# Two-stream modulated transformer trunk with FFNs, retention and neighbourhood attention

A Trainium2 kernel in Tile, and a series of changes to it. Each change is traced through the code, then its result is given.

The kernel keeps two streams of 256 tokens, L and C, resident in SBUF as `h[L]` and `h[C]`, and runs two layers of FFN, mixer and FFN over them (the last mixer and the last FFN update L alone). Most operands of the large matmuls are split into an F32R high half and the F32R remainder, and `acc3` and `abreast` sum three products per term in PSUM. Weights pass through two `raw` buffers and three `whi`/`wlo` buffers under `load`, `prep`, `pump` and `retire`, while modulation columns are made block by block into `modT`. A Python-side time model (`now`, `ready`, `account`) decides where queued steps in `soon`, `later` and `due` are placed among the matmuls. The framework derives the waits for data from the tile accesses in code order, and each tag's buffer count bounds how many of its tiles are live.

## The inputs

The reference program's inputs, by name, type and shape:

~~~text
x: float32 [1, 256, 1024]
c: float32 [1, 1024]
ctx: float32 [1, 256, 1024]
c_ctx: float32 [1024]
w_mod: float32 [2, 1024, 9216]
b_mod: float32 [2, 9216]
norm_g: float32 [2, 3, 1024]
ffn_w_in: float32 [2, 2, 1024, 5632]
ffn_w_out: float32 [2, 2, 2816, 1024]
ret_w_in: float32 [1, 1024, 6144]
ret_w_out: float32 [1, 2048, 1024]
ret_gn_g: float32 [1, 2048]
ret_decay_f: float32 [1, 4]
ret_decay_b: float32 [1, 4]
nat_w_qkv: float32 [1, 1024, 3072]
nat_w_o: float32 [1, 1024, 1024]
nat_rpb: float32 [1, 16, 15, 31]
pool_w: float32 [0, 4, 256, 256]
pool_scale: float32 [0, 1024]
swa_w_qkv: float32 [0, 1024, 1536]
swa_w_o: float32 [0, 1024, 1024]
swa_sink: float32 [0, 16]
final_norm_g: float32 [1024]
~~~

## The kernel

This version passes the check below. Parts that the changes do not touch are left out, as marked.

~~~python
from contextlib import ExitStack
import numpy as np
import concourse.bass as bass
import concourse.tile as tile
from concourse import bass_utils, mybir
from concourse._compat import with_exitstack
F32 = mybir.dt.float32
F32R = mybir.dt.float32r
I32 = mybir.dt.int32
AF = mybir.ActivationFunctionType
ALU = mybir.AluOpType
PSUM = bass.MemoryType.PSUM
AX = mybir.AxisListType
P = 128
D = 1024
KC = D // P
S = 256
T2 = 2 * S
F = 2816
NHC = F // P
HALF = NHC // 2
EPS = 1e-6
WIDE = S + 2
ORDER = (0, 1, 4, 5, 2, 3, 6, 7)
L, C = 0, 1
H_RET = 4
BIG = 1e30
C_ID, C_ONE, C_SEL, C_MEAN = 0, 128, 256, 384
C_PAIR = 386
C_W = 388
T_COS, T_SIN, T_NAT = 0, 256, 768
def host_constants():
# ... lines 33 to 46 left out
    tab[:, T_NAT:T_NAT + S] = np.tile(np.where(inside, 0.0, BIG), (1, 4))
# ... lines 48 to 55 left out
def trunk(ctx, tc, a):
    nc = tc.nc
    cpool = ctx.enter_context(tc.tile_pool(name="cpool", bufs=1))
    wpool = ctx.enter_context(tc.tile_pool(name="wpool", bufs=3))
    slots = ctx.enter_context(tc.tile_pool(name="slots", bufs=24))
    tmp = ctx.enter_context(tc.tile_pool(name="tmp", bufs=4))
    tiny = ctx.enter_context(tc.tile_pool(name="tiny", bufs=4))
    ps_pair = ctx.enter_context(tc.tile_pool(name="ps_pair", bufs=2, space=PSUM))
    ps_one = ctx.enter_context(tc.tile_pool(name="ps_one", bufs=4, space=PSUM))
    uid = [0]
    def nm(s):
        uid[0] += 1
        return f"{s}_{uid[0]}"
    def slot(shape, dt=F32):
        t = slots.tile([P, 1024], dt, tag="slot", name=nm("slot"))
        dims = dict(zip("abc", shape[1:]))
        names = " ".join(dims)
        flat = t[:, :int(np.prod(shape[1:]))]
        return flat if len(dims) == 1 else flat.rearrange(f"p ({names}) -> p {names}", **dims)
    def slots2(shape, dt=F32R):
        return slot(shape, dt), slot(shape, dt)
    def tables():
        t = slot([P, 1024])
        nc.sync.dma_start(out=t, in_=a["tab"])
        return t
    def t512(dt=F32):
        return tmp.tile([P, 512], dt, tag="t512", name=nm("t512"), bufs=5)
    def t256():
        return tmp.tile([P, 256], F32, tag="t256", name=nm("t256"), bufs=5)
    def small(w):
        if w <= 8:
            return tiny.tile([P, 8], F32, tag="few", name=nm("few"), bufs=10)[:, :w]
        return tiny.tile([P, 32], F32, tag="small", name=nm("small"), bufs=4)[:, :w]
    def pair():
        return ps_pair.tile([P, 2, 512], F32, tag="pair", name=nm("pair"))
    def one():
        return ps_one.tile([P, 512], F32, tag="one", name=nm("one"))
    now = {"pe": 0.0, "dve": 0.0, "act": 0.0, "pool": 0.0, "dma": 0.0}
    ready = {}
    HOP = 0.2
    def key(ap):
        return ap.tensor.name
    def account(e, reads, writes, us):
        start = now[e]
        for ap in reads:
            t, by = ready.get(key(ap), (0.0, e))
            start = max(start, t + (HOP if by != e else 0.0))
        now[e] = start + us
        for ap in writes:
            ready[key(ap)] = (now[e], e)
    def ready_at(ap):
        return ready.get(key(ap), (0.0, None))[0] + HOP
    class Engine:
        def __init__(self, e, real, fixed, rate):
            self.e, self.real, self.fixed, self.rate = e, real, fixed, rate
# ... lines 111 to 120 left out
    V = Engine("dve", nc.vector, 0.06, 960.0)
    A_ = Engine("act", nc.scalar, 0.09, 1200.0)
    G_ = Engine("pool", nc.gpsimd, 0.13, 480.0)
    def dma(out, in_):
        nc.sync.dma_start(out=out, in_=in_)
        now["dma"] = max(now["dma"], now["pe"])
        account("dma", [], [out], out.shape[0] * int(np.prod(out.shape[1:])) * 4 / 340e3)
        ready[key(out)] = (now["dma"] + 2.0, "dma")
    con = cpool.tile([P, C_W], F32, name="con")
    sT = cpool.tile([P, KC, 4], F32, name="sT")
    vec = cpool.tile([P, 48 + 8 + 16], F32, name="vec")
    bmod = cpool.tile([P, 2, 72], F32, name="bmod")
    dec = cpool.tile([P, 8], F32, name="dec")
    modT = cpool.tile([P, 2, 2, 72], F32, name="modT")
    h = [cpool.tile([P, KC, S], F32, name=f"h{s}") for s in (L, C)]
    dma(out=sT, in_=a["cT"])
    A_.activation(out=sT, in_=sT, func=AF.Silu)
    ident = con[:, C_ID:C_ID + P]
    ones = con[:, C_ONE:C_ONE + P]
# ... lines 140 to 155 left out
        for f in range(2, 4):
            for hf in range(2):
                plan.extend(a["win"][f, hf * HALF + t] for t in range(HALF))
                plan.extend(a["wout"][f, hf, n] for n in range(KC))
            if f == 2:
                for g in range(4):
                    plan.extend([a["nq"][g], a["nk"][g], a["nv"][g]])
                plan.extend(a["no"][n] for n in range(4))
    plan_all()
    RAWS, SPLITS = 2, 3
    raws, split_tiles = [], []
    state = {"loaded": 0, "freed": 0, "split": 0, "retired": 0, "bg_at": 0.0, "hold": True, "sums": True, "inside": True, "lag": (0.0, 0.0), "tight": False}
    soon = []
    later = {L: [], C: [], "parts": [], None: []}
    due = []
    def free(e, slack=0.0):
        return now[e] <= now["pe"] + slack
    def advance():
        if state["inside"]:
            return
        state["inside"] = True
        go(later[L])
        while soon and not state["tight"] and soon[0][0] <= now["pe"] and ready_at(soon[0][5]) <= now["pe"] + 0.3 and free("dve", 0.5):
            soon.pop(0)[2]()
        go(later[C])
        if not later[C]:
            go(later["parts"])
        go(later[None])
        if due and due[0][0] <= now["pe"] and ready_at(due[0][1][3]) <= now["pe"] and state["sums"]:
            mod_sum(*due.pop(0)[1])
        if not state["hold"] and now["pe"] >= state["bg_at"] and free("dve", 0.2):
            state["bg_at"] = max(state["bg_at"], now["pe"] - 4 * BG_EVERY) + BG_EVERY
            next(bg, None)
        state["inside"] = False
    def go(q):
        while q and q[0][0] <= now["pe"] and (q[0][3] is None or ready_at(q[0][3]) <= now["pe"]) and free(q[0][5], q[0][4]):
            q.pop(0)[2]()
    def at(us, s, k, step, on=None, slack=100.0, e="dve"):
        later[s].append((now["pe"] + us, k, step, on, slack, e))
    def need(s, k):
        while any(x[1] <= k for x in later[s]):
            later[s].pop(0)[2]()
    def mm(out, lhsT, rhs, start, stop):
        nc.tensor.matmul(out, lhsT=lhsT, rhs=rhs, start=start, stop=stop)
        n = int(np.prod(rhs.shape[1:]))
        account("pe", [lhsT, rhs], [out], n / 2400.0 * (1 if rhs.dtype == F32R and n >= 256 else 4) + 0.0025)
        advance()
    def transpose(out, in_):
        nc.tensor.transpose(out=out, in_=in_, identity=ident)
        account("pe", [in_], [out], 0.109)
        advance()
    def load():
        src = plan[state["loaded"]]
        state["loaded"] += 1
        w = src.shape[1] * src.shape[2]
        t = wpool.tile([P, 2048], F32, tag="raw", name=nm("raw"), bufs=RAWS)
        dma(out=t[:, :w], in_=src.rearrange("p x y -> p (x y)"))
        raws.append((t, src.shape))
    def prep():
        raw, shape = raws.pop(0)
        tile_no = state["split"]
        state["split"] += 1
        w = shape[1] * shape[2]
        hi = wpool.tile([P, 2048], F32R, tag="whi", name=nm("whi"), bufs=SPLITS)
        lo = wpool.tile([P, 2048], F32R, tag="wlo", name=nm("wlo"), bufs=SPLITS)
        m = w // 2
        for i, c in enumerate((slice(0, m), slice(m, w))):
            def first(c=c):
                A_.copy(out=hi[:, c], in_=raw[:, c])
            def second(c=c, i=i):
                V.tensor_tensor(out=lo[:, c], in0=raw[:, c], in1=hi[:, c].bitcast(F32), op=ALU.subtract)
                if i == 1:
                    state["freed"] += 1
                    pump()
            soon.append((now["pe"] + state["lag"][0] + 0.3 + i, tile_no, first, 0, i, raw))
            soon.append((now["pe"] + state["lag"][1] + 1.5 + 1.2 * i, tile_no, second, 1, i, hi))
        soon.sort(key=lambda x: (x[1], x[3], x[4]))
        split_tiles.append((hi, lo, shape, tile_no))
    def pump():
        while True:
            if raws and state["split"] - state["retired"] < SPLITS:
                prep()
            elif state["loaded"] < len(plan) and state["loaded"] - state["freed"] < RAWS:
                load()
            else:
                return
    def force(tile_no, part, half=1, earlier=True):
        while True:
            wanted = [x for x in soon if x[1] < tile_no and earlier or x[1] == tile_no and x[3] <= part and x[4] <= half]
            if not wanted:
                return
            soon.remove(wanted[0])
            wanted[0][2]()
    def weight(lazy=False):
        while not split_tiles:
            soon.pop(0)[2]() if soon else pump()
        hi, lo, shape, tile_no = split_tiles.pop(0)
        if not lazy:
            force(tile_no, 1)
        n = shape[1] * shape[2]
        r = lambda t: t[:, :n].rearrange("p (k c) -> p k c", k=shape[1])
        return (r(hi), r(lo), tile_no) if lazy else (r(hi), r(lo))
    def retire(lag=(0.0, 0.0)):
        state["retired"] += 1
        state["lag"] = lag
        pump()
        state["lag"] = (0.0, 0.0)
    bg_list = [(0, b, (0, 1)) for b in range(4, 18)]
    bg_list += [(1, b, (0, 1) if b < 10 else (0,)) for b in range(18)]
    made = set()
    quarters = [(l, b, q) for l, b, _ in bg_list for q in range(4)]
    loaded = []
    def mod_load():
        if len(loaded) < len(quarters):
            l, b, q = quarters[len(loaded)]
            t = wpool.tile([P, 2, 512], F32, tag="mraw", name=nm("mraw"), bufs=2)
            dma(out=t, in_=a["wmod"][l, b, q // 2][:, 2 * (q % 2):2 * (q % 2) + 2, :])
            loaded.append(t)
    BG_EVERY = 2.2
    def bg_steps():
# ... lines 276 to 278 left out
        for l, blk, vecs in bg_list:
            accs = {v: cpool.tile([P, 512], F32, tag=f"acc{v}", name=nm("acc"), bufs=1) for v in vecs}
            for q in range(4):
                for k in range(2):
                    for v in vecs:
# ... lines 284 to 287 left out
                        else:
                            V.scalar_tensor_tensor(out=accs[v], in0=w, scalar=sc, in1=accs[v], op0=ALU.mult, op1=ALU.add)
                        yield
                n += 1
                mod_load()
            red = small(32).rearrange("p (v n) -> p v n", v=2)
            for v in vecs:
                tr = t512()
                V.transpose(out=tr, in_=accs[v])
                V.tensor_reduce(out=red[:, v, :], in_=tr.rearrange("p (n j) -> p n j", j=32), axis=AX.X, op=ALU.add)
                yield
            due.append((now["pe"] + 4.0, (l, blk, vecs, red)))
# ... lines 300 to 310 left out
    s_parts = cpool.tile([P, KC, 4], F32R, name="s_parts")
# ... lines 312 to 314 left out
    def start_loads(blk):
        for q in range(4):
            blocks[blk, q] = slot([P, 2, 512])
            dma(out=blocks[blk, q], in_=a["wmod"][0, blk, q // 2][:, 2 * (q % 2):2 * (q % 2) + 2, :])
    def high(blk, q):
        highs[blk, q] = slot([P, 2, 512], F32R)
        A_.copy(out=highs[blk, q], in_=blocks[blk, q])
    def low(e, blk, q):
        lows[blk, q] = slot([P, 2, 512], F32R)
        e.tensor_tensor(out=lows[blk, q], in0=blocks[blk, q], in1=highs[blk, q].bitcast(F32), op=ALU.subtract)
    def mod(blk, midway={}):
        ps = one()[0:4, :]
        for q in range(4):
            if q in midway:
                midway[q]()
            for k in range(2):
                kk = 2 * q + k
                ends = dict(start=kk == 0, stop=False), dict(start=False, stop=kk == KC - 1)
                if (blk, q) in highs:
                    mm(ps, lhsT=s_parts[:, kk, :], rhs=highs[blk, q][:, k, :], **ends[0])
                    mm(ps, lhsT=s_parts[:, kk, :], rhs=lows[blk, q][:, k, :], **ends[1])
                else:
                    mm(ps, lhsT=sT[:, kk, :], rhs=blocks[blk, q][:, k, :], start=kk == 0, stop=kk == KC - 1)
        return lambda: mod_end(blk, ps)
    def mod_end(blk, ps):
        row = t512()
        A_.copy(out=row[0:4, :], in_=ps)
        def turn():
            pt = one()
            for c in range(4):
                mm(pt[:, 2 * c:2 * c + 2], lhsT=row[0:4, c * P:(c + 1) * P], rhs=con[0:4, C_PAIR:C_PAIR + 2], start=True, stop=True)
            for v in range(2):
                V.tensor_tensor(out=modT[:, 0, v, 4 * blk:4 * blk + 4], in0=pt[:, v:8:2], in1=bmod[:, 0, 4 * blk:4 * blk + 4], op=ALU.add)
                made.add((0, v, blk))
        return turn
    def mcol(l, v, j, w, kk=slice(0, KC)):
        c0 = (j * 3 + w) * KC
        assert all((l, v, (c0 + k) // 4) in made for k in range(kk.start, kk.stop))
        return modT[:, l, v, c0 + kk.start:c0 + kk.stop]
    def gate(l, j, streams, factor):
        g = {}
        for s in streams:
            if factor == 1.0:
                g[s] = mcol(l, s, j, 2)
            else:
                g[s] = tiny.tile([P, KC], F32, tag="gate", name=nm("gate"), bufs=2)
                V.tensor_scalar(out=g[s], in0=mcol(l, s, j, 2), scalar1=factor, scalar2=None, op0=ALU.mult)
        return g
    sums = {}
    def square(s, k, brisk):
        if s not in sums:
            sums[s] = [t256(), 1]
            A_.activation(out=sums[s][0], in_=h[s][:, k, :], func=AF.Square)
            return
        sq = t256()
        A_.activation(out=sq, in_=h[s][:, k, :], func=AF.Square)
        acc, n = sums[s]
        sums[s][1] += 1
        if n == 1:
            step = lambda: V.scalar_tensor_tensor(out=acc, in0=sq, scalar=EPS * D / P, in1=acc, op0=ALU.add, op1=ALU.add)
        else:
            step = lambda: (G_ if n < (4 if brisk else KC - 1) else V).tensor_tensor(out=acc, in0=sq, in1=acc, op=ALU.add)
        at(1.4 if brisk else 0.6, s, -1, step)
    def rstd_rows(s):
        acc, _ = sums.pop(s)
        ps = one()
        for t in range(2):
            mm(ps[:, 2 * t:2 * t + 2], lhsT=acc[:, t * P:(t + 1) * P], rhs=con[:, C_MEAN:C_MEAN + 2], start=True, stop=True)
        return rsqrt(ps[:, 0:4:2], ps[:, 1:4:2])
    def first_squares(s, k):
        sq = t512()
        A_.activation(out=sq, in_=h[s][:, k:k + 2, :].rearrange("p k t -> p (k t)"), func=AF.Square)
        return sq
    def add_squares(e, acc, sq, eps=0.0):
        e.scalar_tensor_tensor(out=acc, in0=sq, scalar=eps * D / P / 2, in1=acc, op0=ALU.add, op1=ALU.add)
        return acc
    def first_rows(acc):
        ps = one()
        for t in range(2):
            for i in range(2):
                mm(ps[:, 2 * t:2 * t + 2], lhsT=acc[:, i * S + t * P:i * S + t * P + P], rhs=con[:, C_MEAN:C_MEAN + 2], start=i == 0, stop=i == 1)
        return ps[:, 0:4:2], ps[:, 1:4:2]
    def rsqrt(xh, xh2):
        n = xh.shape[1]
        y, t = small(n), small(n)
        V.tensor_scalar(out=y.bitcast(I32), in0=xh.bitcast(I32), scalar1=-0.5, scalar2=519526879.0, op0=ALU.mult, op1=ALU.add)
        V.tensor_tensor(out=t, in0=y, in1=y, op=ALU.mult)
        V.tensor_tensor(out=t, in0=t, in1=xh, op=ALU.mult)
        V.scalar_tensor_tensor(out=t, in0=t, scalar=5.0 / 3.0, in1=t, op0=ALU.add, op1=ALU.mult)
        V.scalar_tensor_tensor(out=y, in0=t, scalar=1.25, in1=y, op0=ALU.add, op1=ALU.mult)
        V.tensor_tensor(out=t, in0=y, in1=y, op=ALU.mult)
        V.tensor_tensor(out=t, in0=t, in1=xh2, op=ALU.mult)
        V.scalar_tensor_tensor(out=y, in0=t, scalar=1.5, in1=y, op0=ALU.add, op1=ALU.mult)
        return y
    def rstd_diag(y):
        dg = t256()
        for t in range(2):
            V.tensor_scalar(out=dg[:, t * P:(t + 1) * P], in0=ident, scalar1=y[:, t:t + 1], scalar2=1.5, op0=ALU.mult, op1=ALU.mult)
        return dg
    def rstd_cols(dg):
        bc = one()
        for t in range(2):
            mm(bc[:, t * P:(t + 1) * P], lhsT=ones, rhs=dg[:, t * P:(t + 1) * P], start=True, stop=True)
        return bc
    def norm_tiles():
        return [slots2([P, 2, 512]) for _ in range(4)]
    def normed(l, j, s, xt, bc, ks, spread=False):
        kk = slice(ks[0], ks[-1] + 1)
        for i, step in enumerate(norm_steps(l, j, s, xt, bc, ks, kk)):
            if spread:
                at(0.0, s, i - 1, step, bc, 0.6 if s == L else 0.4)
            else:
                step()
    def norm_steps(l, j, s, xt, bc, ks, kk):
        aa = tiny.tile([P, KC], F32, tag="scl", name=nm("scl"), bufs=2)
        V.scalar_tensor_tensor(out=aa[:, kk], in0=mcol(l, s, j, 1, kk), scalar=1.0, in1=ng[:, l, j, kk], op0=ALU.add, op1=ALU.mult)
        low = []
        def step(k):
            if k is not None:
                hi, lo = xt[k // 2]
                o = (slice(None), k % 2, slice(s * S, s * S + S))
                t = t256()
                bb = mcol(l, s, j, 0, slice(k, k + 1))
                V.scalar_tensor_tensor(out=t, in0=h[s][:, k, :], scalar=aa[:, k:k + 1], in1=bc[:, :S], op0=ALU.mult, op1=ALU.mult)
                A_.activation(out=hi[o], in_=t, func=AF.Identity, bias=bb, scale=1.0)
            if low:
                low.pop()()
            if k is not None:
                low.append(lambda: V.scalar_tensor_tensor(out=lo[o], in0=t, scalar=bb, in1=hi[o].bitcast(F32), op0=ALU.add, op1=ALU.subtract))
        return [lambda k=k: step(k) for k in list(ks) + [None]]
    class Raw:
        def __init__(self, l, j):
            self.xt = norm_tiles()
            self.scale = slot([P, S])
            self.known, self.then = False, []
            self.aa = tiny.tile([P, KC], F32, tag="scl", name=nm("scl"), bufs=2)
            V.scalar_tensor_tensor(out=self.aa, in0=mcol(l, L, j, 1), scalar=1.0, in1=ng[:, l, j], op0=ALU.add, op1=ALU.mult)
            bb = mcol(l, L, j, 0)
            for i, (hi, lo) in enumerate(self.xt):
                o = (slice(None), slice(None), slice(S, WIDE))
                src = bb[:, 2 * i:2 * i + 2].unsqueeze(2).broadcast_to([P, 2, WIDE - S])
                A_.copy(out=hi[o], in_=src)
                V.tensor_tensor(out=lo[o], in0=src, in1=hi[o].bitcast(F32), op=ALU.subtract)
        def chunk(self, k):
            hi, lo = (x[:, k % 2, 0:S] for x in self.xt[k // 2])
            src, a_ = h[L][:, k, :], self.aa[:, k:k + 1]
            A_.activation(out=hi, in_=src, func=AF.Copy, scale=a_)
            at(0.0, C, k, lambda: V.scalar_tensor_tensor(out=lo, in0=src, scalar=a_, in1=hi.bitcast(F32), op0=ALU.mult, op1=ALU.subtract), hi)
        def done(self, s):
            def rows():
                got.append(rstd_diag(rstd_rows(s)))
                at(0.0, s, -1, columns, got[0])
            def columns():
                bc = rstd_cols(got[0])
                A_.copy(out=self.scale, in_=bc[:, 0:S])
                state["tight"] = False
                self.known = True
                for step in self.then:
                    step()
            got = []
            at(0.0, s, -1, rows, sums[s][0])
        def when_known(self, step):
            if self.known:
                step()
            else:
                self.then.append(step)
    def split(out_hi, out_lo, src):
        A_.copy(out=out_hi, in_=src)
        V.tensor_tensor(out=out_lo, in0=src, in1=out_hi.bitcast(F32), op=ALU.subtract)
    def acc3(out, terms):
        n = len(terms)
        for i, (wh, wl, xh, xl) in enumerate(terms):
            mm(out, lhsT=wh, rhs=xh, start=i == 0, stop=False)
            mm(out, lhsT=wh, rhs=xl, start=False, stop=False)
            mm(out, lhsT=wl, rhs=xh, start=False, stop=i == n - 1)
    def acc3_steps(out, terms):
        n = len(terms)
        for i, term in enumerate(terms):
            acc3_part(out, [term], i == 0, i == n - 1)
            yield
    def acc3_part(out, terms, first, last):
        for i, (wh, wl, xh, xl) in enumerate(terms):
            mm(out, lhsT=wh, rhs=xh, start=first and i == 0, stop=False)
            mm(out, lhsT=wh, rhs=xl, start=False, stop=False)
            mm(out, lhsT=wl, rhs=xh, start=False, stop=last and i == len(terms) - 1)
    def abreast(xt, s, pairs, ks=range(KC), late=False):
        xc = cols((s,))
        need(s, ks[0])
        for _, w in pairs:
            force(w[2], 1, ks[-1] * 2 // KC, ks[-1] == KC - 1)
        for parts in ((0, 1), (2,)) if late else ((0, 1, 2),):
            for k in ks:
                need(s, k)
                for bank, (wh, wl, _) in pairs:
                    for b in range(2):
                        wc = slice(b * P, b * P + P)
                        xh, xl = xt[k // 2][0][:, k % 2, xc], xt[k // 2][1][:, k % 2, xc]
                        out = bank[:, b * S:b * S + S]
                        terms = (wh, xh), (wh, xl), (wl, xh)
                        for n in parts:
                            mm(out, lhsT=terms[n][0][:, k, wc], rhs=terms[n][1], start=k + b + n == 0, stop=k == KC - 1 and b == 1 and n == 2)
# ... lines 516 to 571 left out
    def xterms(xt, wh, wl, wc, xc):
        return [(wh[:, k, wc], wl[:, k, wc], xt[k // 2][0][:, k % 2, xc], xt[k // 2][1][:, k % 2, xc]) for k in range(KC)]
    def cols(ss):
        return slice(ss[0] * S, ss[0] * S + S * len(ss))
    def ffn(l, i, xt, streams, g, done, ahead=None, raw=None, between=None, third=(16.0, 16.0)):
        every = cols(streams)
        wide = slice(0, WIDE) if raw else every
        def gated_raw(t):
# ... lines 580 to 582 left out
            def first():
                V.tensor_copy(out=b_, in_=ps[:, :, S])
                V.tensor_tensor(out=u.rearrange("p (b t) -> p b t", b=2), in0=ps[:, :, 0:S],
                                in1=raw.scale.unsqueeze(1).broadcast_to([P, 2, S]), op=ALU.mult)
                A_.activation(out=si, in_=u[:, 0:S], func=AF.Silu, bias=b_[:, 0:1], scale=1.0)
            def second():
                V.scalar_tensor_tensor(out=gg, in0=u[:, S:T2], scalar=b_[:, 1:2], in1=si, op0=ALU.add, op1=ALU.mult)
                A_.copy(out=hi, in_=gg)
            def third():
                V.tensor_tensor(out=lo, in0=gg, in1=hi.bitcast(F32), op=ALU.subtract)
            for step, on in ((first, ps), (second, si), (third, hi)):
                at(0.0, L, t, step, on)
        def gated_part(dst, xc, a_, b_):
            si, gg = t512(), t512()
            shape = lambda x: x if len(a_.shape) == 2 else x.rearrange("p (s t) -> p s t", t=S)
            A_.activation(out=shape(si[:, xc]), in_=a_, func=AF.Silu)
            V.tensor_tensor(out=shape(gg[:, xc]), in0=b_, in1=shape(si[:, xc]), op=ALU.mult)
            split(dst[:, 0, xc], dst[:, 1, xc], gg[:, xc])
# ... lines 601 to 639 left out
            def finish(n, ps, ss):
                for s in ss:
                    residual(s, n, ps[:, s * S:s * S + S], g[s], hf == 1)
                if raw and hf == 1:
                    emit(n)
# ... lines 645 to 678 left out
    def emit(n):
# ... lines 680 to 682 left out
        V.tensor_scalar(out=t, in0=h[L][:, n, :], scalar1=vec[:, 48 + n:49 + n], scalar2=1.5, op0=ALU.mult, op1=ALU.mult)
        def turn():
            for c in range(2):
                transpose(out_ps[c][:, n // 4, (n % 4) * P:(n % 4) * P + P], t[:, c * P:(c + 1) * P])
        at(0.0, None, -1, turn, t)
    def residual(s, n, ps, g, last=False):
        V.scalar_tensor_tensor(out=h[s][:, n, :], in0=ps, scalar=g[:, n:n + 1], in1=h[s][:, n, :], op0=ALU.mult, op1=ALU.add)
        if last:
            square(s, n, False)
# ... lines 692 to 709 left out
    def masks(hd, lg):
# ... lines 711 to 720 left out
        t2 = t512()
        A_.activation(out=r(t2), in_=et[1][:, 0], func=AF.Exp, scale=lg[:, hd:hd + 1])
        A_.activation(out=r(u), in_=et[1][:, 1], func=AF.Exp, scale=lg[:, 4 + hd:5 + hd])
        V.tensor_tensor(out=m[:, :, 0:S], in0=r(t2), in1=r(u), op=ALU.add)
        return m
    def retention(xt, g, done, tab, m, lg):
        cosb = tab[:, T_COS:T_COS + S].unsqueeze(1).broadcast_to([P, 2, S])
        sinb = tab[:, T_SIN:T_SIN + 2 * S].rearrange("p (d t) -> p d t", d=2)
        def rope(q, ps):
            ta, tb = t512(), t512()
            ta3 = ta.rearrange("p (d t) -> p d t", d=2)
            tb3 = tb.rearrange("p (d t) -> p d t", d=2)
            V.tensor_tensor(out=ta3, in0=ps, in1=cosb, op=ALU.mult)
            V.tensor_tensor(out=tb3, in0=ps[:, ::-1, :], in1=sinb, op=ALU.mult)
            V.tensor_tensor(out=ta3, in0=ta3, in1=tb3, op=ALU.add)
            split(q[0][:, :, 0:S], q[1][:, :, 0:S], ta3)
        def proj_qk(first):
            out = [slots2([P, 2, 512]), slots2([P, 2, 512])]
            if first:
                state["hold"] = True
                ws = [weight(True), weight(True)]
                pss = [pair(), pair()]
                def made_(i):
                    q, p3 = out[i], pss[i].rearrange("p s (d t) -> p s d t", d=2)
                    split(q[0][:, :, S:T2], q[1][:, :, S:T2], p3[:, C])
                    rope(q, p3[:, L])
# ... lines 747 to 749 left out
                for q in out:
                    wh, wl = weight()
                    ps = pair()
                    for d in range(2):
                        acc3(ps[:, d, :], xterms(xt, wh, wl, slice(d * P, d * P + P), slice(0, T2)))
                    retire()
                    split(q[0][:, :, S:T2], q[1][:, :, S:T2], ps[:, :, S:T2])
                    rope(q, ps[:, :, 0:S])
            return out
        def proj_v(first):
            v = [slots2([P, 2, 512]) for _ in range(2)]
            if first:
                ps = [one() for _ in range(4)]
            else:
                pp = [pair(), pair()]
                ps = [pp[t // 2][:, t % 2, :] for t in range(4)]
            for kh in range(2):
                wh, wl = weight()
                for t in range(4):
                    o = ps[t]
                    for k in range(4):
                        xh = xt[2 * kh + k // 2][0][:, k % 2, t * P:(t + 1) * P]
                        xl = xt[2 * kh + k // 2][1][:, k % 2, t * P:(t + 1) * P]
                        mm(o, lhsT=xh, rhs=wh[:, k, :], start=kh == 0 and k == 0, stop=False)
                        mm(o, lhsT=xh, rhs=wl[:, k, :], start=False, stop=False)
                        mm(o, lhsT=xl, rhs=wh[:, k, :], start=False, stop=kh == 1 and k == 3)
                    if kh == 1 and first:
                        split(v[t // 2][0][:, t % 2, :], v[t // 2][1][:, t % 2, :], o)
                    elif kh == 1 and t % 2 == 1:
                        split(*v[t // 2], pp[t // 2])
                retire()
            return v
        def scores(q, k, m):
            ac = slots2([P, 2, 512])
            al = slot([P, 2, 2, S], F32R)
            for jc in (2, 3, 0, 1):
                ctxk = jc >= 2
                w = T2 if ctxk else S
                key = slice(jc * P, jc * P + P)
                ps = one()
                acc3(ps[:, :w], [(k[0][:, d, key], k[1][:, d, key], q[0][:, d, :w], q[1][:, d, :w]) for d in range(2)])
                t = t512()
                mk = m[:, jc - 2, :] if ctxk else m[:, jc, S:T2]
                V.scalar_tensor_tensor(out=t[:, :w], in0=ps[:, :w], scalar=1.0 / 16.0, in1=mk, op0=ALU.mult, op1=ALU.mult)
                dst = [ac[0][:, jc - 2, :], ac[1][:, jc - 2, :]] if ctxk else [al[:, 0, jc, :], al[:, 1, jc, :]]
                split(*dst, t[:, :w])
            return ac, al
        def proj_g(sg, halves, w):
            ps = pair()
            for d in halves:
                acc3(ps[:, d, :], xterms(xt, *w, slice(d * P, d * P + P), slice(0, T2)))
                if d == 1:
                    retire()
            A_.activation(out=sg[:, halves[0]:halves[-1] + 1, :], in_=ps[:, halves[0]:halves[-1] + 1, :], func=AF.Silu)
        def apply(ac, al, v):
            st = small(24).rearrange("p (t s) -> p t s", t=4)
# ... lines 806 to 808 left out
            for t in (2, 3, 0, 1):
                o = one()
                pss.append((t, o))
                qs = slice(t * P, t * P + P)
                terms = [(ac[0][:, c, qs], ac[1][:, c, qs], v[1][0][:, c, :], v[1][1][:, c, :]) for c in range(2)]
# ... lines 814 to 817 left out
                V.bn_aggr(out=mv[:, t, :], in_=st[:, t, :])
            V.tensor_scalar(out=xh, in0=mv[:, :, 1], scalar1=EPS, scalar2=-0.5, op0=ALU.add, op1=ALU.mult)
            V.tensor_scalar(out=xh2, in0=xh, scalar1=2.25, scalar2=None, op0=ALU.mult)
            y = rsqrt(xh, xh2)
# ... lines 822 to 847 left out
            def terms(n, xc, ks=range(4)):
                wh, wl = ws[n // 4]
                nc_ = slice((n % 4) * P, (n % 4) * P + P)
                return [(wh[:, k, nc_], wl[:, k, nc_], z2[k // 2][0][:, k % 2, xc], z2[k // 2][1][:, k % 2, xc]) for k in ks]
# ... lines 852 to 902 left out
    def neighbourhood(xt, g, tab):
# ... lines 904 to 908 left out
        LANES = (slice(0, 64), slice(64, P))
# ... lines 910 to 931 left out
        def k_parts(g4, kt, ps, c):
            for e, o in enumerate(LANES):
                part(3 * g4 + 1, lambda e=e, o=o: A_.copy(out=kt[e][o, :, c], in_=ps[o]), ps, "act")
            for e, o in enumerate(LANES):
                part(3 * g4 + 1, lambda e=e, o=o: V.tensor_tensor(out=kt[e][LANES[1 - e], :, c], in0=ps[o], in1=kt[e][o, :, c].bitcast(F32), op=ALU.subtract), kt[e])
        def part(no, step, on, e="dve"):
            at(0.0, "parts", no, step, on, 0.8, e)
        def room(no):
            need("parts", no - 2)
            return pair()
# ... lines 942 to 958 left out
        def proj_v(g4):
            w = weight()
            vt = slots2([P, 4, S])
            ps = room(3 * g4 + 2)
            for t in range(4):
                yield from v_tile(ps[:, t // 2, (t % 2) * S:(t % 2) * S + S], w, t)
            retire()
            for b in range(2):
                v_parts(g4, vt[b], ps[:, b, :])
            proj[g4]["v"] = vt
        def v_parts(g4, vt, ps):
            quarters = vt.rearrange("p a (q c) -> p a q c", q=4)
            hi, lo = quarters[:, :, 0::3, :], quarters[:, :, 1:3, :]
            src = ps.rearrange("p (a q c) -> p a q c", a=4, q=2)
            part(3 * g4 + 2, lambda: A_.copy(out=hi, in_=src), ps, "act")
            part(3 * g4 + 2, lambda: V.tensor_tensor(out=lo, in0=src, in1=hi.bitcast(F32), op=ALU.subtract), vt)
# ... lines 975 to 1001 left out
        def drain(steps):
            for _ in steps:
                pass
# ... lines 1005 to 1012 left out
        def weigh(i, hd, qc, b3, qt, kt):
# ... lines 1014 to 1022 left out
            def normalise():
                V.reciprocal(out=sm, in_=sm)
                V.tensor_scalar(out=t, in0=t, scalar1=sm, scalar2=None, op0=ALU.mult)
            at(0.0, None, i, lambda: A_.activation(out=t, in_=t, func=AF.Exp, bias=mn, scale=-1.0, accum_out=sm), mn)
            at(0.0, None, i, normalise, sm)
            return t
        def turn(qc, t, pt):
            ps = one()
            for c in range(4):
                transpose(ps[:, c * P:(c + 1) * P], t[:, c * P:(c + 1) * P])
            qo = slice(qc * P, qc * P + P)
            split(pt[0][:, :, qo], pt[1][:, :, qo], ps.rearrange("p (c t) -> p c t", c=4))
# ... lines 1035 to 1053 left out
        WAIT = "a head is to be mixed first"
# ... lines 1055 to 1095 left out
        def fill(on):
            start = now["pe"]
            while ready_at(on) > now["pe"] + 0.1 and next(rest, WAIT) is not WAIT:
                pass
            left[0] -= now["pe"] - start
        def until(g4, what):
            start = now["pe"]
            while what not in proj.get(g4, {}):
                next(rest)
            left[0] -= now["pe"] - start
        DEEP, AHEAD, RESERVE, SHARE = 2, 1, 2, 0.95
        units = [(hd, qc) for hd in range(16) for qc in range(2)]
        need(None, -1)
        for i in range(len(units) + DEEP):
            if i < len(units):
                hd, qc = units[i]
                if qc == 0 and hd + 1 < 16:
                    bias[hd + 1] = biases(hd + 1)
                until(units[min(i + AHEAD, len(units) - 1)][0] // 4, "k")
                need("parts", hd // 4 * 3 + 1)
                tiles[i] = weigh(i, hd, qc, bias[hd], proj[hd // 4]["q"], proj[hd // 4]["k"])
            if i >= DEEP:
                hd, qc = units[i - DEEP]
                if qc == 0:
                    pts[hd] = slots2([P, 4, S])
                need(None, i - DEEP)
                need("parts", 2)
                turn(qc, tiles.pop(i - DEEP), pts[hd])
            more = len(units) + DEEP + RESERVE - i
            portion(SHARE / more)
            if i >= DEEP and qc == 1:
                until(units[min(i - DEEP + AHEAD + 1, len(units) - 1)][0] // 4, "v")
                mix(hd, pts.pop(hd), proj[hd // 4]["v"])
            portion((1.0 - SHARE) / more)
        drain(rest)
        need(L, 15)
        raw.append(Raw(1, 2))
        A_.activation(out=small(2), in_=sT[:, 0, 0:2], func=AF.Silu)
        state["tight"] = True
        drain(project_out(3, (1,)))
        raw[0].done(L)
        return raw[0]
    BOTH = (L, C)
    start_loads(0)
    for t, name in ((dec, "dec"), (con, "con"), (bmod, "bmod")):
        dma(out=t, in_=a[name])
    dma(out=h[L], in_=a["x0"][L])
    start_loads(2)
    dma(out=vec, in_=a["vec"])
    load()
    dma(out=h[C], in_=a["x0"][C])
    load()
    start_loads(1)
    start_loads(3)
    lg = decay_logs()
    A_.activation(out=small(4), in_=sT[:, 0, :], func=AF.Silu)
    rows, diag, scale = {}, {}, {}
    def diagonal(s):
        diag[s] = rstd_diag(rsqrt(*rows[s]))
    def columns(s):
        scale[s] = rstd_cols(diag[s])
    end = mod(0)
    sums_l = first_squares(L, 0)
    for k in range(2, KC, 2):
        add_squares(V, sums_l, first_squares(L, k), EPS if k == 2 else 0.0)
    def early():
        rows[L] = first_rows(sums_l)
        turn = end()
        for q in (2, 3):
            high(2, q)
            low(V, 2, q)
        diagonal(L)
        turn()
    end_2 = mod(2, {2: early})
    turn_2 = end_2()
    columns(L)
    turn_2()
    pump()
    xt = norm_tiles()
    force(0, 0, 0)
    sums_c = []
    for i, step in enumerate(norm_steps(0, 0, L, xt, scale[L], range(4), slice(0, 4))):
        step()
        if i >= 2:
            sums_c.append(first_squares(C, 2 * len(sums_c)))
    sums_c.append(first_squares(C, 6))
    force(0, 1, 0)
    def between(banks, ws):
        half = lambda i, s, ks=range(4): abreast(xt, s, [(banks[i][s], ws[i])], ks, True)
        half(0, L)
        add_squares(V, sums_c[0], sums_c[1])
        add_squares(V, sums_c[2], sums_c[3])
        add_squares(V, sums_c[0], sums_c[2], EPS)
        half(1, L)
        rows[C] = first_rows(sums_c[0])
        diagonal(C)
        for q in range(2):
            high(1, q)
        columns(C)
        for i, step in enumerate(norm_steps(0, 0, C, xt, scale[C], range(4), slice(0, 4))):
            step()
            if i >= 2:
                low(V, 1, i - 2)
                if i < 4:
                    high(1, i)
        half(0, C)
        low(V, 1, 3)
        for q in range(4):
            high(3, q)
            low(V, 3, q)
        turn_1 = mod(1)()
        force(1, 1)
        turn_3 = mod(3)()
        turn_1()
        half(1, C, range(1))
        turn_3()
        half(1, C, range(1, 4))
        for s in BOTH:
            normed(0, 0, s, xt, scale[s], range(4, KC))
        state["inside"] = False
    def chain(l, j):
        box = []
        def done(s):
            got = []
            def apply():
                if not box:
                    box.extend(norm_tiles())
                normed(l, j, s, box, rstd_cols(got[0]), range(KC), True)
                state["tight"] = False
            def rows():
                got.append(rstd_diag(rstd_rows(s)))
                at(0.0, s, -1, apply, got[0])
            at(0.0, s, -1, rows, sums[s][0], 0.05 if s == C else 100.0)
        return box, done
    for l in range(2):
        box, done = chain(l, 1)
        mixer = []
        ahead = (lambda: mixer.extend([tables(), masks(0, lg), lg])) if l == 0 else (lambda: mixer.append(tables()))
        ffn(l, 0, xt, BOTH, GateLater(lambda l=l: gate(l, 0, BOTH, 0.5)), done, ahead, between=between if l == 0 else None, third=(16.0, 16.0) if l == 0 else (6.0, 6.0))
        xt = box
        if l == 0:
            box, done = chain(l, 2)
            retention(xt, GateLater(lambda: gate(0, 1, BOTH, 1.0)), done, *mixer)
        else:
            raw = neighbourhood(xt, GateLater(lambda: gate(1, 1, (L,), 1.0)), *mixer)
        if l == 0:
            xt = box
            box, done = chain(1, 0)
            ffn(l, 1, xt, BOTH, GateLater(lambda: gate(0, 2, BOTH, 0.5)), done)
            xt = box
        else:
            ffn(l, 1, raw.xt, (L,), GateLater(lambda: gate(1, 2, (L,), 0.5)), lambda s: None, raw=raw)
    need(L, KC)
    need(None, KC)
    y = rstd_rows(L)
    for i in range(2):
        for t in range(2):
            o, src = slot([P, 512]), out_ps[t][:, i, :]
            if t == 0:
                A_.activation(out=o, in_=src, func=AF.Copy, scale=y[:, t:t + 1])
            else:
                V.tensor_scalar(out=o, in0=src, scalar1=y[:, t:t + 1], scalar2=None, op0=ALU.mult)
            nc.sync.dma_start(out=a["out"][t * P:(t + 1) * P, i * 512:(i + 1) * 512], in_=o)
class GateLater(dict):
    def __init__(self, make):
        super().__init__()
        self.make = make
    def __missing__(self, s):
        self.update(self.make())
        return self[s]
def host_layout(i):
    f = lambda n: np.asarray(i[n], np.float32)
    c_ = np.ascontiguousarray
    kt = lambda w: w.reshape(KC, P, -1)
    out = {}
    feat = lambda v: v.reshape(-1, P).T
    xs = np.stack([f("x")[0], f("ctx")[0]])
    out["x0"] = c_(xs.transpose(0, 2, 1).reshape(2, KC, P, S).transpose(0, 2, 1, 3))
    cT = np.zeros((P, KC, 4), np.float32)
    cT[:, :, 0:2] = np.stack([f("c")[0], f("c_ctx")]).reshape(2, KC, P).transpose(2, 1, 0)
# ... lines 1276 to 1295 left out
def kernel(**inputs):
# ... lines 1297 to 1299 left out
    aps = {n: nc.dram_tensor(f"in_{n}", v.shape, mybir.dt.from_np(v.dtype), kind="ExternalInput").ap() for n, v in arrays.items()}
    aps["out"] = nc.dram_tensor("out_y", (S, D), F32, kind="ExternalOutput").ap()
# ... lines 1302 to 1308 left out
~~~

## The check

Each version is built for the chip and then run in the instruction-level simulator with its race detector on. The run must end, and the outputs must be finite and agree with the reference within bounds. A version can fail by a data race (a PSUM bank conflict among them), a semaphore race, a deadlock, NaN or inf, wrong values, a read of memory that it has not written, or a refusal by the build. The simulator fills memory that was never written with NaN and refuses most reads of bytes that still belong to an earlier tile. Tile gives a tile its slot at its first write; tiles of one tag take their slots in the order in which the code first writes them, while other ready work may be reordered; a deadlock over slots is found when the kernel is built.

## Change 1, to the kernel above

~~~diff
--- before.py
+++ after.py
@@ -165,6 +165,7 @@
     RAWS, SPLITS = 2, 3
     raws, split_tiles = [], []
     state = {"loaded": 0, "freed": 0, "split": 0, "retired": 0, "bg_at": 0.0, "hold": True, "sums": True, "inside": True, "lag": (0.0, 0.0), "tight": False}
+    state["low"] = V
     soon = []
     later = {L: [], C: [], "parts": [], None: []}
     due = []
@@ -223,7 +224,7 @@
             def first(c=c):
                 A_.copy(out=hi[:, c], in_=raw[:, c])
             def second(c=c, i=i):
-                V.tensor_tensor(out=lo[:, c], in0=raw[:, c], in1=hi[:, c].bitcast(F32), op=ALU.subtract)
+                state["low"].tensor_tensor(out=lo[:, c], in0=raw[:, c], in1=hi[:, c].bitcast(F32), op=ALU.subtract)
                 if i == 1:
                     state["freed"] += 1
                     pump()
@@ -381,12 +382,18 @@
         for t in range(2):
             mm(ps[:, 2 * t:2 * t + 2], lhsT=acc[:, t * P:(t + 1) * P], rhs=con[:, C_MEAN:C_MEAN + 2], start=True, stop=True)
         return rsqrt(ps[:, 0:4:2], ps[:, 1:4:2])
-    def first_squares(s, k):
-        sq = t512()
-        A_.activation(out=sq, in_=h[s][:, k:k + 2, :].rearrange("p k t -> p (k t)"), func=AF.Square)
+    def first_squares(s, k, pool=False):
+        sq, x = t512(), h[s][:, k:k + 2, :].rearrange("p k t -> p (k t)")
+        if pool:
+            G_.tensor_tensor(out=sq, in0=x, in1=x, op=ALU.mult)
+        else:
+            A_.activation(out=sq, in_=x, func=AF.Square)
         return sq
     def add_squares(e, acc, sq, eps=0.0):
-        e.scalar_tensor_tensor(out=acc, in0=sq, scalar=eps * D / P / 2, in1=acc, op0=ALU.add, op1=ALU.add)
+        if e is G_:
+            e.tensor_tensor(out=acc, in0=sq, in1=acc, op=ALU.add)
+        else:
+            e.scalar_tensor_tensor(out=acc, in0=sq, scalar=eps * D / P / 2, in1=acc, op0=ALU.add, op1=ALU.add)
         return acc
     def first_rows(acc):
         ps = one()
@@ -1142,8 +1149,8 @@
     dma(out=h[L], in_=a["x0"][L])
     start_loads(2)
     dma(out=vec, in_=a["vec"])
+    dma(out=h[C], in_=a["x0"][C])
     load()
-    dma(out=h[C], in_=a["x0"][C])
     load()
     start_loads(1)
     start_loads(3)
@@ -1160,56 +1167,52 @@
         add_squares(V, sums_l, first_squares(L, k), EPS if k == 2 else 0.0)
     def early():
         rows[L] = first_rows(sums_l)
-        turn = end()
+        diagonal(L)
+        end()()
         for q in (2, 3):
             high(2, q)
             low(V, 2, q)
-        diagonal(L)
-        turn()
-    end_2 = mod(2, {2: early})
-    turn_2 = end_2()
-    columns(L)
-    turn_2()
+    end_2 = mod(2, {1: early, 3: lambda: columns(L)})
+    sums_c = [first_squares(C, k, k >= 4) for k in range(0, KC, 2)]
+    add_squares(V, sums_c[0], sums_c[1])
+    add_squares(G_, sums_c[2], sums_c[3])
+    end_2()()
     pump()
     xt = norm_tiles()
-    force(0, 0, 0)
-    sums_c = []
+    state["low"] = G_
+    force(0, 1, 0)
     for i, step in enumerate(norm_steps(0, 0, L, xt, scale[L], range(4), slice(0, 4))):
         step()
-        if i >= 2:
-            sums_c.append(first_squares(C, 2 * len(sums_c)))
-    sums_c.append(first_squares(C, 6))
-    force(0, 1, 0)
+        if i == 2:
+            force(1, 1, 0, False)
     def between(banks, ws):
         half = lambda i, s, ks=range(4): abreast(xt, s, [(banks[i][s], ws[i])], ks, True)
         half(0, L)
-        add_squares(V, sums_c[0], sums_c[1])
-        add_squares(V, sums_c[2], sums_c[3])
-        add_squares(V, sums_c[0], sums_c[2], EPS)
+        rows[C] = first_rows(add_squares(V, sums_c[0], sums_c[2], EPS))
+        for q in range(4):
+            high(1, q)
+            low(V if q < 2 else G_, 1, q)
+        diagonal(C)
+        high(3, 0)
+        low(G_, 3, 0)
         half(1, L)
-        rows[C] = first_rows(sums_c[0])
-        diagonal(C)
-        for q in range(2):
-            high(1, q)
         columns(C)
-        for i, step in enumerate(norm_steps(0, 0, C, xt, scale[C], range(4), slice(0, 4))):
-            step()
-            if i >= 2:
-                low(V, 1, i - 2)
-                if i < 4:
-                    high(1, i)
+        end = mod(1)
+        normed(0, 0, C, xt, scale[C], range(4))
+        high(3, 1)
+        turn = end()
+        high(3, 2)
+        high(3, 3)
+        for q in range(1, 4):
+            low(V, 3, q)
+        state["low"] = V
+        force(1, 1)
         half(0, C)
-        low(V, 1, 3)
-        for q in range(4):
-            high(3, q)
-            low(V, 3, q)
-        turn_1 = mod(1)()
-        force(1, 1)
-        turn_3 = mod(3)()
-        turn_1()
-        half(1, C, range(1))
-        turn_3()
-        half(1, C, range(1, 4))
+        turn()
+        turn = mod(3)()
+        half(1, C, range(2))
+        turn()
+        half(1, C, range(2, 4))
         for s in BOTH:
             normed(0, 0, s, xt, scale[s], range(4, KC))
         state["inside"] = False
~~~

The change moves some opening squares, sums and low-half subtractions to GpSimd and reorders the first modulation blocks, norms and matmuls. Two things are to be checked: whether each `slot` that `high` and `low` take for blocks 1 and 3 is released by work issued ahead of it, and whether the five `t512` buffers hold all of `sums_c` beside the rows of `mod_end`.

The tag "slot" has 24 buffers. `start_loads` writes 16 tiles, `early` writes 4 for block 2, and the L norm writes both halves of `xt[0]` and `xt[1]`, which makes 24. Blocks 1 and 3 then take 8 tiles each, so 16 releases are needed. `mod(0)` and `mod(2)`, issued earlier, end the use of block 0's 4 tiles, block 2's 4 and its 4 highs and lows. The last four are block 1's raw tiles, read by `high(1, q)` and `low(V if q < 2 else G_, 1, q)` ahead of `high(3, 0)`. Every release therefore stands ahead of its taker.

The `t512` order is four L squares, block 0's `row`, four `sums_c`, block 2's `row`. `add_squares` and `first_rows(sums_l)` have read all L squares before `sums_c` starts, so `row` plus `sums_c` is five. `end()()` has issued that row's readers before block 2's `row`. Rows for blocks 1 and 3 follow `first_rows` on `sums_c[0]`. The folds [0]+[1], [2]+[3], [0]+[2] count each square once.

Verdict: it passes the check.

Result: the version passed the check.

## Change 2, on top of change 1

This one passes the check and is taken as given; a later change starts from it.

~~~diff
--- before.py
+++ after.py
@@ -211,9 +211,9 @@
         w = src.shape[1] * src.shape[2]
         t = wpool.tile([P, 2048], F32, tag="raw", name=nm("raw"), bufs=RAWS)
         dma(out=t[:, :w], in_=src.rearrange("p x y -> p (x y)"))
-        raws.append((t, src.shape))
+        raws.append((t, src.shape, src))
     def prep():
-        raw, shape = raws.pop(0)
+        raw, shape, src = raws.pop(0)
         tile_no = state["split"]
         state["split"] += 1
         w = shape[1] * shape[2]
@@ -224,12 +224,16 @@
             def first(c=c):
                 A_.copy(out=hi[:, c], in_=raw[:, c])
             def second(c=c, i=i):
-                state["low"].tensor_tensor(out=lo[:, c], in0=raw[:, c], in1=hi[:, c].bitcast(F32), op=ALU.subtract)
+                A_.activation(out=lo[:, c], in_=hi[:, c].bitcast(F32), func=AF.Copy, scale=-1.0)
+                nc.gpsimd.dma_start(out=lo[:, c], in_=src.rearrange("p x y -> p (x y)")[:, c].bitcast(F32R), accum_op=ALU.add)
+                now["dma"] = max(now["dma"], now["act"])
+                account("dma", [], [lo], P * m * 4 / 340e3)
+                ready[key(lo)] = (now["dma"] + 3.0, "dma")
                 if i == 1:
                     state["freed"] += 1
                     pump()
             soon.append((now["pe"] + state["lag"][0] + 0.3 + i, tile_no, first, 0, i, raw))
-            soon.append((now["pe"] + state["lag"][1] + 1.5 + 1.2 * i, tile_no, second, 1, i, hi))
+            soon.append((now["pe"] + state["lag"][0] + 1.2 + i, tile_no, second, 1, i, hi))
         soon.sort(key=lambda x: (x[1], x[3], x[4]))
         split_tiles.append((hi, lo, shape, tile_no))
     def pump():
@@ -766,6 +770,7 @@
         def proj_v(first):
             v = [slots2([P, 2, 512]) for _ in range(2)]
             if first:
+                state["sums"] = False
                 ps = [one() for _ in range(4)]
             else:
                 pp = [pair(), pair()]
@@ -785,6 +790,7 @@
                     elif kh == 1 and t % 2 == 1:
                         split(*v[t // 2], pp[t // 2])
                 retire()
+            state["sums"] = True
             return v
         def scores(q, k, m):
             ac = slots2([P, 2, 512])
~~~

## Change 3, on top of change 2

~~~diff
--- before.py
+++ after.py
@@ -224,11 +224,7 @@
             def first(c=c):
                 A_.copy(out=hi[:, c], in_=raw[:, c])
             def second(c=c, i=i):
-                A_.activation(out=lo[:, c], in_=hi[:, c].bitcast(F32), func=AF.Copy, scale=-1.0)
-                nc.gpsimd.dma_start(out=lo[:, c], in_=src.rearrange("p x y -> p (x y)")[:, c].bitcast(F32R), accum_op=ALU.add)
-                now["dma"] = max(now["dma"], now["act"])
-                account("dma", [], [lo], P * m * 4 / 340e3)
-                ready[key(lo)] = (now["dma"] + 3.0, "dma")
+                V.tensor_tensor(out=lo[:, c], in0=raw[:, c], in1=hi[:, c].bitcast(F32), op=ALU.subtract)
                 if i == 1:
                     state["freed"] += 1
                     pump()
~~~

The change replaces the negated copy and accumulating DMA in `second` with a VectorE subtraction of `hi` from `raw`, keeping the newer due time. Two things are to be checked: whether each half of `hi` is written before `second` reads it at that due time, and whether a `raw` buffer stays held until the subtraction has read it, given `state["freed"]` and `RAWS`.

`prep` queues four entries per tile and sorts by `(x[1], x[3], x[4])`: `first` for half 0, `first` for half 1, `second` for half 0, `second` for half 1. Their offsets are 0.3, 1.3, 1.2 and 2.2, so one `second` is due before a `first`, but `advance` tests only `soon[0]`. `force` also walks the list in order, and a call for half 0 takes that half's `first`, then its `second`. Each `A_.copy` into `hi[:, c]` is thus traced before the `V.tensor_tensor` that reads it, and the framework makes VectorE wait for that write.

A `raw` tile has four readers, two copies and two subtractions. `state["freed"] += 1` runs in the `second` of half 1, after its subtraction is traced, and the other three readers precede it. `pump` loads only while loaded minus freed is below `RAWS`, which is 2 and equals `bufs`. The next load's DMA waits for a slot whose readers are all issued ahead of it, and none of those readers needs that load.

Verdict: it passes the check.

Result: the version passed the check.

## Change 4, on top of change 1

~~~diff
--- before.py
+++ after.py
@@ -1188,31 +1188,33 @@
     def between(banks, ws):
         half = lambda i, s, ks=range(4): abreast(xt, s, [(banks[i][s], ws[i])], ks, True)
         half(0, L)
-        rows[C] = first_rows(add_squares(V, sums_c[0], sums_c[2], EPS))
+        add_squares(V, sums_c[0], sums_c[1])
+        add_squares(V, sums_c[2], sums_c[3])
+        add_squares(V, sums_c[0], sums_c[2], EPS)
+        half(1, L)
+        rows[C] = first_rows(sums_c[0])
+        diagonal(C)
+        for q in range(2):
+            high(1, q)
+        columns(C)
+        for i, step in enumerate(norm_steps(0, 0, C, xt, scale[C], range(4), slice(0, 4))):
+            step()
+            if i >= 2:
+                low(V, 1, i - 2)
+                if i < 4:
+                    high(1, i)
+        half(0, C)
+        low(V, 1, 3)
         for q in range(4):
-            high(1, q)
-            low(V if q < 2 else G_, 1, q)
-        diagonal(C)
-        high(3, 0)
-        low(G_, 3, 0)
-        half(1, L)
-        columns(C)
-        end = mod(1)
-        normed(0, 0, C, xt, scale[C], range(4))
-        high(3, 1)
-        turn = end()
-        high(3, 2)
-        high(3, 3)
-        for q in range(1, 4):
+            high(3, q)
             low(V, 3, q)
-        state["low"] = V
+        turn_1 = mod(1)()
         force(1, 1)
-        half(0, C)
-        turn()
-        turn = mod(3)()
-        half(1, C, range(2))
-        turn()
-        half(1, C, range(2, 4))
+        turn_3 = mod(3)()
+        turn_1()
+        half(1, C, range(1))
+        turn_3()
+        half(1, C, range(1, 4))
         for s in BOTH:
             normed(0, 0, s, xt, scale[s], range(4, KC))
         state["inside"] = False
~~~

The change puts back the earlier body of `between` while leaving the reordered code ahead of it as it is. Two things are to be checked: whether `sums_c[0]` counts each square of `h[C]` exactly once when `first_rows` reads it, and whether the weight splits that follow are right with the engine that `state["low"]` then names.

`add_squares` writes in place: `out=acc` with `in1=acc`. The four tiles of `sums_c` start as the squares of chunk pairs 0-1, 2-3, 4-5 and 6-7; call them S0 to S3. Ahead of `between`, the kept lines `add_squares(V, sums_c[0], sums_c[1])` and `add_squares(G_, sums_c[2], sums_c[3])` already make S0+S1 and S2+S3. The restored body adds both again, giving S0+2·S1 and S2+2·S3, then joins them. `first_rows(sums_c[0])` therefore counts chunks 2, 3, 6 and 7 twice. With equal energy per chunk the sum is 1.5 times too large and `scale[C]` is 0.82 of its value. Every C column of `xt` is made with the wrong `scale[C]`, the first FFN adds the error to `h[C]`, and the C keys in `scores` carry it to L.

With `state["low"] = V` gone from `between`, `second` stays on `G_`. Its operands `raw`, `hi` and `lo` lie in SBUF, and the subtraction is the same, so the splits are right. The four `sums_c` tiles plus block 2's `row` fill exactly five `t512` buffers, so that tag does not stop the build, and the output is wrong.

Verdict: it gives wrong values.

Result: the version gave wrong values.

~~~text
output 0 (1, 256, 1024): relative error 1.476e-01 (under 2e-2 is asked for); farthest at (0, 190, 443): -13.82505989074707 for 0.1262037754058838
~~~
